# A change to a kernel

A Trainium2 kernel in raw Bass. Each change is traced through the code before it is run; then its result is given, and at the end why.

## The inputs

From the reference program:

~~~python
D_MODEL = 1024
BATCH = 1
SEQ = 256
DEPTH = 2
PLE_DIM = 256
ROPE_THETA = 500000.0
NORM_EPS = 1e-6
Q_BLOCK = 128
DA_HEADS = 4
DA_DQK = 64
DA_DV = 2 * DA_DQK
DA_ROT = DA_DQK // 4
SSD_HEADS = 8
SSD_HEADDIM = 64
SSD_DINNER = SSD_HEADS * SSD_HEADDIM
SSD_GROUPS = 2
SSD_DSTATE = 128
SSD_CONV = 4
SSD_CHUNK = 128
SSD_CONV_DIM = SSD_DINNER + 2 * SSD_GROUPS * SSD_DSTATE
GLA_HEADS = 4
GLA_DK = 64
GLA_DV = 128
GLA_GATE_RANK = 16
GLA_GATE_NORMALIZER = 16.0
GLA_CHUNK = 64
DA_WIDTH = DA_HEADS * DA_DV
GLA_WIDTH = GLA_HEADS * GLA_DV
MIX_WIDTH = DA_WIDTH + SSD_DINNER + GLA_WIDTH
D_FF = -(-8 * D_MODEL // (3 * 256)) * 256
IN_SIZES = (
    DA_HEADS * 2 * DA_DQK,
    DA_HEADS * 2 * DA_DQK,
    DA_WIDTH,
    SSD_DINNER,
    SSD_CONV_DIM,
    SSD_HEADS,
    GLA_HEADS * GLA_DK,
    GLA_HEADS * GLA_DK,
    GLA_WIDTH,
    GLA_WIDTH,
    GLA_GATE_RANK,
)
IN_COLS = sum(IN_SIZES)
IN_SPLITS = tuple(int(v) for v in np.cumsum(IN_SIZES)[:-1])
DEPTH_2 = 1
def setup_inputs(seed=0):
    out = dict(first_inputs(seed))
    for name, value in second_inputs(seed + 1).items():
        if name != "x":
            out[name + "_2"] = value
    return out
def setup_inputs(seed=0):
    import zlib
    import numpy as np
    out = dict(_drawn_inputs(seed))
    spreads = {}
    factors = {'da_q_norm': 3.383,
     'da_k_norm': 4.221,
     'da_lambda_q1': 2.843,
     'da_sub_norm': 3.709,
     'ssd_norm': 2.718,
     'gla_b_gate': 5.251,
     'gla_norm': 3.696,
     'norm1_g_2': 3.499,
     'hg_lower_bounds_2': 3.283,
     'hg_norm_g_2': 5.91,
     'conv_b_2': 3.985,
     'lru_b_r_2': 8.0,
     'lru_b_i_2': 7.051,
     'norm2_g_2': 3.295,
     'b_group_2': 4.441,
     'b_router_2': 5.323,
     'final_g_2': 2.818}
    for name, (base, spread) in spreads.items():
        noise = np.random.default_rng([zlib.crc32(name.encode()), seed]).standard_normal(out[name].shape)
        drawn = base * np.exp(spread * noise) if base else spread * noise
        out[name] = __import__('jax').numpy.asarray(drawn.astype(out[name].dtype))
    for name, factor in factors.items():
        out[name] = (out[name] * factor).astype(out[name].dtype)
    return out
~~~

## The kernel

This version passes the check below. Parts that the changes do not touch are left out, as marked.

~~~python
import math
from contextlib import ExitStack
import concourse.bass as bass
from concourse import mybir
import numpy as np
F32 = mybir.dt.float32
I32 = mybir.dt.int32
ACT = mybir.ActivationFunctionType
ALU = mybir.AluOpType
AX = mybir.AxisListType
P = 128
D = 1024
KD = D // P
SEQ = 256
NT = SEQ // P
DEPTH = 2
# ... lines 17 to 23 left out
GLA_H, GLA_DK, GLA_DV, GLA_C, GLA_RANK = 4, 64, 128, 64, 16
# ... lines 25 to 29 left out
NM = 16
# ... lines 31 to 33 left out
NG, EPG = 4, 8
NE = NG * EPG
# ... lines 36 to 40 left out
LEVELS = [64, 32, 16, 8, 4, 2, 1]
# ... lines 42 to 52 left out
    + [tile for i in range(N_LEVELS) for tile in [(("lev", i), 2)] + [(("unit", u), 1) for u in UNITS_AFTER[i]]]
# ... lines 54 to 60 left out
    for layer in range(DEPTH):
# ... lines 62 to 69 left out
ROWS1 = 58
CP1 = dict(an=0, fn=8, cw=16, cb=48, gb=56)
CP2 = dict(n1=0, lb=8, cw=16, cb=48, br=56, bi=64, lam=72)
BC1 = dict(gq=(0, 64), gk=(64, 64), lq1=(128, 64), lk1=(192, 64), lq2=(256, 64), lk2=(320, 64),
           gsub=(384, 128), dtb=(512, 8), alog=(520, 8), dsk=(528, 8), ssdn=(536, 512), glan=(1048, 128))
# ... lines 75 to 125 left out
def program(nc, d, out):
# ... lines 127 to 139 left out
    with ExitStack() as ctx:
# ... lines 141 to 143 left out
        def sem(name):
            if name not in sems:
                sems[name] = ctx.enter_context(nc.semaphore(name))
            return sems[name]
        ring = sb("weights", [P, NB, SLOT])
        h = sb("h", [P, NT, D])
        hmeta = sb("h_meta", [P, D])
# ... lines 151 to 154 left out
        prow1 = mix[:, 0, 0:P]
        prow2 = mix[:, 0, P:2 * P]
        cp1 = sb("cp1", [P, DEPTH * ROWS1])
        cp2 = sb("cp2", [P, 80])
        gw2 = sb("gw2", [GLA_RANK, DEPTH, 256])
        wrt = sb("wrt", [P, KD, NG + NE])
        ident = sb("ident", [P, P])
        tri = sb("tri", [P, P])
# ... lines 163 to 165 left out
        lev = sb("lev", [P, 8, P])
        xi = sb("xi", [P, P], I32)
        xs_ = sb("xs_", [P, P], I32)
        xf = sb("xf", [P, P])
        pos = sb("pos", [P, NT], I32)
        posf = sb("posf", [P, NT])
        ang = sb("ang", [P, NT, 8])
        angk = sb("angk", [P, NT, 8])
        angi = sb("angi", [P, NT, 8], I32)
        cos = sb("cos", [P, NT, 8])
        passes = sb("passes", [P, 1], I32)
        place_i = sb("place_i", [P, SL], I32)
        sin = sb("sin", [P, NT, 8])
        frq = sb("frq", [P, 8])
        st1 = sb("st1", [P, 64])
        st2 = sb("st2", [P, 64])
        mhalf = sb("mhalf", [P, 64])
# ... lines 183 to 239 left out
        gb = c.take(KD, SEQ)
# ... lines 241 to 249 left out
        S = c.take(2, HG_H, P)
# ... lines 251 to 277 left out
        def bc1v(layer, name):
            o, n = BC1[name]
            return bc[:, layer * NBC1 + o:layer * NBC1 + o + n]
        def bc2v(name):
            o, n = BC2[name]
            return bc[:, o:o + n]
# ... lines 284 to 288 left out
            def next(self, name, by=1):
                self.seen[name] = self.seen.get(name, 0) + by
                return self.seen[name]
# ... lines 292 to 305 left out
        def _(sp):
# ... lines 307 to 356 left out
            sp.wait_ge(sem("xn_ready"), 2 * DEPTH + 3)
# ... lines 358 to 360 left out
        def _(g):
            n = Counts()
            g.memset(ident[:, :], 0.0).then_inc(sem("g_zero"), 1)
# ... lines 364 to 371 left out
            g.affine_select(out=ident[:, :], in_=ident[:, :], compare_op=ALU.not_equal, fill=1.0, base=0,
                            pattern=[[-1, P]], channel_multiplier=1).then_inc(sem("masks"), 1)
            g.affine_select(out=tri[:, :], in_=ones[:, :], compare_op=ALU.is_ge, fill=0.0, base=0,
                            pattern=[[1, P]], channel_multiplier=-1).then_inc(sem("masks"), 1)
            g.affine_select(out=tri64[:, :], in_=tri64[:, :], compare_op=ALU.is_ge, fill=0.0, base=0,
                            pattern=[[1, P]], channel_multiplier=-1).then_inc(sem("masks"), 1)
            g.affine_select(out=neg[:, :], in_=neg[:, :], compare_op=ALU.is_ge, fill=-1e30, base=0,
                            pattern=[[-1, P]], channel_multiplier=1).then_inc(sem("masks"), 1)
            g.iota(xi[:, :], pattern=[[1, P]], base=0, channel_multiplier=0).then_inc(sem("iotas"), 1)
            g.iota(xs_[:, :], pattern=[[0, P]], base=0, channel_multiplier=1).then_inc(sem("iotas"), 1)
            g.iota(place_i[:, :], pattern=[[1, SL]], base=0, channel_multiplier=0).then_inc(sem("iotas"), 1)
# ... lines 383 to 419 stand in the diff
                    g.wait_ge(sem("layer_done"), n.next("layer_done"))
                g.memset(kz[:, :, :], 0.0)
# ... lines 422 to 428 left out
                rsqrt(2)
                g.wait_ge(sem("ptm_free"), n.next("ptm_free"))
# ... lines 431 to 439 stand in the diff
                g.wait_ge(sem("w_ready"), n.next("w_ready"))
                if i:
                    g.wait_ge(psum_full(TILE["lev", i - 1] + 1), fills(TILE["lev", i - 1] + 1))
# ... lines 443 to 451 left out
        def _(pe):
# ... lines 453 to 476 left out
            def transposes(tile, src, cols, q=P):
                b = claim(tile)
                for j, at in enumerate(cols):
                    ins = nc.tensor.transpose(b[:, q * j:q * j + q], src[0:q, at:at + P], ident[0:q, 0:q])
# ... lines 481 to 503 left out
            pe.wait_ge(sem("rows_loaded"), 16 * 17)
            pe.wait_ge(sem("masks"), 4)
            for i, (src, r) in enumerate(((prow1, DEPTH * ROWS1), (prow2, 80))):
                b = claim(i)
                nc.tensor.transpose(b[:, 0:r], src[0:r, :], ident[0:r, 0:r]).then_inc(psum_full(i), 1)
            ch = 0
            for layer in range(DEPTH):
# ... lines 511 to 513 left out
                for i in range(4):
                    pe.wait_ge(psum_free(T("n1") + i), fills(T("n1") + i))
# ... lines 516 to 596 left out
                    pe.wait_ge(sem("bc_loaded"), 16 * 27)
# ... lines 598 to 733 left out
            for i in range(N_LEVELS):
# ... lines 735 to 740 left out
                for t in range(NT):
                    tile = TILE["lev", i] + t
# ... lines 743 to 768 left out
            for i, name in enumerate(("lr_r", "lr_i")):
# ... lines 770 to 795 left out
            pe.wait_ge(sem("merged_ready"), n.next("merged_ready"))
            ch = rows_out(TILE["wo2"], ch, KD, lambda k, t: mTt[:, k, P * t:P * t + P], True)
            pe.wait_ge(sem("xn_ready"), n.next("xn_ready"))
# ... lines 799 to 805 stand in the diff
                    ins = mm(b[:, 64 * t:64 * t + NG + NE], xT[:, k, NM + P * t:NM + P * t + P], wrt[:, k, :], start=(k == 0), stop=(k == KD - 1))
            ins.then_inc(psum_full(TILE["rt"]), 1)
            assert ch == N_LOADS, (ch, N_LOADS)
            pe.wait_ge(sem("chosen_ready"), n.next("chosen_ready"))
            b = claim(TILE["rk"])
            mm(b[:, 0:NE], tri[:, :], chosen[:, 0, :], start=True, stop=True)
            mm(b[:, NE:2 * NE], tri[:, :], chosen[:, 1, :], start=True, stop=False)
# ... lines 813 to 823 left out
            def pair(n):
# ... lines 825 to 834 left out
                for t in range(NT):
                    ins = nc.tensor.transpose(psum[2][:, P * t:P * t + P], pickw[:, t, :], ident[:, :])
# ... lines 837 to 878 left out
        def _(act):
            n = Counts()
# ... lines 881 to 891 stand in the diff
                    for t in range(NT):
                        copy(tm[:, t, col:col + 512], T(name) + t, psum[(T(name) + t) % NPS][:, :], func)
                if layer:
                    act.wait_ge(sem("arena_free"), n.next("arena_free"))
                tokens("q", 0)
# ... lines 897 to 902 stand in the diff
                act.wait_ge(sem("conv_sum"), n.next("conv_sum"))
                act.activation(cx[:, :, :], cx[:, :, :], ACT.Silu).then_inc(sem("conv_ready"), 1)
# ... lines 905 to 907 left out
                act.activation(s8[:, 6:8, 0:8], s8[:, 6:8, 0:8], ACT.Exp, scale=-1.0).then_inc(sem("act_step"), 1)
                act.wait_ge(sem("act_step"), n.next("act_step"))
                act.activation(s8[:, 6:8, 0:8], s8[:, 6:8, 0:8], ACT.Ln, bias=1.0).then_inc(sem("softplus_ln"), 1)
                act.activation(s8[:, 8, 0:8], bc1v(layer, "alog"), ACT.Exp).then_inc(sem("softplus_ln"), 1)
# ... lines 912 to 930 left out
                act.activation(gtmp, gtmp, ACT.Exp, scale=-1.0).then_inc(sem("act_step"), 1)
# ... lines 932 to 937 left out
                act.activation(enb, gcum, ACT.Exp, scale=-1.0)
# ... lines 939 to 963 left out
            act.activation(kT, fT, ACT.Sigmoid, scale=-1.0).then_inc(sem("act_step"), 1)
# ... lines 965 to 988 left out
            for i in range(N_LEVELS):
                if i < len(LEVELS):
# ... lines 991 to 993 left out
                    act.activation(wlev, wlev, ACT.Exp, scale=-1.0).then_inc(sem("w_ready"), 1)
# ... lines 995 to 1007 left out
            act.activation(s8[:, 20, 0:8], s8[:, 20, 0:8], ACT.Exp, scale=-1.0).then_inc(sem("act_step"), 1)
# ... lines 1009 to 1011 left out
            act.activation(th, ra, ACT.Tanh, scale=-1.0).then_inc(sem("act_step"), 1)
# ... lines 1013 to 1015 left out
            act.activation(iu[:, :, NM:], iu[:, :, NM:], ACT.Tanh, scale=math.sqrt(2 / math.pi)).then_inc(sem("gelu_tanh"), 1)
# ... lines 1017 to 1037 left out
        def _(v):
            n = Counts()
            TT, TS, STT = nc.vector.tensor_tensor, nc.vector.tensor_scalar, nc.vector.scalar_tensor_tensor
            def bank(tile):
                return psum[tile % NPS]
            def rsqrt(cols, width):
                TS(st1[:, 0:cols], st1[:, 0:cols], 1.0 / width, EPS, ALU.mult, ALU.add).then_inc(sem("power_asked"), 1)
                v.wait_ge(sem("power_done"), n.next("power_done"))
            def norm_rows(layer_gain=None, gain_row=None, meta=False):
                for t in range(NT):
                    nc.vector.tensor_tensor_reduce(out=xn[:, t, :], in0=h[:, t, :], in1=h[:, t, :], scale=1.0, scalar=0.0,
                                                        op0=ALU.mult, op1=ALU.add, accum_out=st1[:, t:t + 1]).then_inc(sem("dve_step"), 1)
                    v.wait_ge(sem("dve_step"), n.next("dve_step"))
                if meta:
                    v.memset(st1[:, 2:3], 1.0).then_inc(sem("dve_step"), 1)
                    v.wait_ge(sem("dve_step"), n.next("dve_step"))
                    nc.vector.tensor_tensor_reduce(out=mflat[0:NM, 0:D], in0=hmeta[0:NM, :], in1=hmeta[0:NM, :], scale=1.0, scalar=0.0,
                                                        op0=ALU.mult, op1=ALU.add, accum_out=st1[0:NM, 2:3]).then_inc(sem("dve_step"), 1)
                    v.wait_ge(sem("dve_step"), n.next("dve_step"))
                rsqrt(3 if meta else 2, D)
                if meta:
                    TS(hmeta[0:NM, :], hmeta[0:NM, :], st2[0:NM, 2:3], None, ALU.mult).then_inc(sem("dve_step"), 1)
                    v.wait_ge(sem("dve_step"), n.next("dve_step"))
                for t in range(NT):
                    ins = TS(xn[:, t, :], h[:, t, :], st2[:, t:t + 1], None, ALU.mult)
                    if gain_row is not None:
                        ins.then_inc(sem("dve_step"), 1)
                        v.wait_ge(sem("dve_step"), n.next("dve_step"))
# ... lines 1066 to 1069 left out
                        ins.then_inc(sem("dve_step"), 1)
                        v.wait_ge(sem("dve_step"), n.next("dve_step"))
            def norm_evac(tile, gain):
                for t in range(NT):
                    for half in range(2):
# ... lines 1075 to 1080 left out
                        else:
                            TT(dst, src, gain[:, 4 * half:4 * half + 4].unsqueeze(2).to_broadcast([P, 4, P]), ALU.mult).then_inc(psum_free(k), 1)
            def add_rows(tile):
                for i in range(4):
                    k = tile + i
                    dst = h[:, i // 2, 512 * (i % 2):512 * (i % 2) + 512]
# ... lines 1087 to 1128 stand in the diff
            for layer in range(DEPTH):
                T = lambda name: TILE[name, layer]
# ... lines 1131 to 1136 stand in the diff
                qk = [tm[:, t, 0:1024].rearrange("p (h d) -> p h d", d=DQK) for t in range(NT)]
                for t in range(NT):
                    TT(xn[:, t, :], tm[:, t, 0:1024], tm[:, t, 0:1024], ALU.mult).then_inc(sem("dve_step"), 1)
                    v.wait_ge(sem("dve_step"), n.next("dve_step"))
                    nc.vector.reduce_sum(st1[:, 16 * t:16 * t + 16], xn[:, t, :].rearrange("p (h d) -> p h d", d=DQK), axis=AX.X).then_inc(sem("dve_step"), 1)
                    v.wait_ge(sem("dve_step"), n.next("dve_step"))
                rsqrt(32, DQK)
                for t in range(NT):
                    TT(qk[t], qk[t], st2[:, 16 * t:16 * t + 16].unsqueeze(2).to_broadcast([P, 16, DQK]), ALU.mult).then_inc(sem("dve_step"), 1)
                    v.wait_ge(sem("dve_step"), n.next("dve_step"))
                    for i, name in enumerate(("gq", "gk")):
                        TT(qk[t][:, 8 * i:8 * i + 8, :], qk[t][:, 8 * i:8 * i + 8, :],
                                bc1v(layer, name).unsqueeze(1).to_broadcast([P, 8, DQK]), ALU.mult).then_inc(sem("dve_step"), 1)
                        v.wait_ge(sem("dve_step"), n.next("dve_step"))
                    x1, x2 = qk[t][:, :, 0:8], qk[t][:, :, 8:16]
                    c_ = cos[:, t, :].unsqueeze(1).to_broadcast([P, 16, 8])
                    s_ = sin[:, t, :].unsqueeze(1).to_broadcast([P, 16, 8])
                    r = [xn[:, t, 128 * i:128 * i + 128].rearrange("p (h d) -> p h d", d=8) for i in range(4)]
                    TT(r[0], x1, c_, ALU.mult).then_inc(sem("dve_step"), 1)
                    v.wait_ge(sem("dve_step"), n.next("dve_step"))
                    TT(r[1], x2, s_, ALU.mult).then_inc(sem("dve_step"), 1)
                    v.wait_ge(sem("dve_step"), n.next("dve_step"))
                    TT(r[2], x2, c_, ALU.mult).then_inc(sem("dve_step"), 1)
                    v.wait_ge(sem("dve_step"), n.next("dve_step"))
                    TT(r[3], x1, s_, ALU.mult).then_inc(sem("dve_step"), 1)
                    v.wait_ge(sem("dve_step"), n.next("dve_step"))
                    TT(x1, r[0], r[1], ALU.subtract).then_inc(sem("dve_step"), 1)
                    v.wait_ge(sem("dve_step"), n.next("dve_step"))
# ... lines 1165 to 1169 left out
                        ins.then_inc(sem("dve_step"), 1)
                        v.wait_ge(sem("dve_step"), n.next("dve_step"))
# ... lines 1172 to 1179 left out
                for m in range(KD):
                    TS(cx[:, m, :], xbc[:, m, 0:SEQ], cpl[:, 16 + m:17 + m], cpl[:, 48 + m:49 + m], ALU.mult, ALU.add).then_inc(sem("dve_step"), 1)
                    v.wait_ge(sem("dve_step"), n.next("dve_step"))
                    for j in range(1, CONV):
                        STT(cx[:, m, :], xbc[:, m, j:j + SEQ], cpl[:, 16 + 8 * j + m:17 + 8 * j + m], cx[:, m, :], ALU.mult, ALU.add).then_inc(sem("dve_step"), 1)
                        v.wait_ge(sem("dve_step"), n.next("dve_step"))
# ... lines 1186 to 1188 left out
                dtb = bc1v(layer, "dtb").unsqueeze(1).to_broadcast([P, NT, 8])
                TT(dtr, dtr, dtb, ALU.add).then_inc(sem("dt_ready"), 1)
                v.wait_ge(sem("dt_ready"), n.next("dt_ready"))
                for i in range(2):
                    nc.vector.tensor_tensor_reduce(out=s8[:, 9:11, :].rearrange("p a b -> p (a b)"), in0=bc1v(layer, f"lq{i + 1}"),
                                                        in1=bc1v(layer, f"lk{i + 1}"), scale=1.0, scalar=0.0, op0=ALU.mult,
                                                        op1=ALU.add, accum_out=s8[:, 5, i:i + 1]).then_inc(sem("dve_step"), 1)
                    v.wait_ge(sem("dve_step"), n.next("dve_step"))
                v.sem_inc(sem("lam_dots"), 1)
                v.wait_ge(sem("lam_exp"), n.next("lam_exp"))
                lam = s8[:, 4, 2:3]
                TT(lam, s8[:, 4, 0:1], s8[:, 4, 1:2], ALU.subtract).then_inc(sem("dve_step"), 1)
                v.wait_ge(sem("dve_step"), n.next("dve_step"))
                TS(lam, lam, lambda_init(layer), None, ALU.add).then_inc(sem("dve_step"), 1)
                v.wait_ge(sem("dve_step"), n.next("dve_step"))
                v.wait_ge(sem("softplus_ln"), n.next("softplus_ln", 2))
                TS(dtr, dtr, 0.0, None, ALU.max).then_inc(sem("dve_step"), 1)
                v.wait_ge(sem("dve_step"), n.next("dve_step"))
                TT(dtr, dtr, s8[:, 6:8, 0:8], ALU.add).then_inc(sem("dve_step"), 1)
                v.wait_ge(sem("dve_step"), n.next("dve_step"))
                dA = s8[:, 2:4, 0:8]
                STT(dA, dtr, -1.0, s8[:, 8, 0:8].unsqueeze(1).to_broadcast([P, NT, 8]), ALU.mult, ALU.mult).then_inc(sem("dve_step"), 1)
                v.wait_ge(sem("dve_step"), n.next("dve_step"))
                v.sem_inc(sem("da_ready"), 1)
                for t in range(NT):
                    o = P * t
                    for i in range(4):
# ... lines 1216 to 1219 left out
                        if t:
                            TS(dst[:, :, 0:P], src[:, :, 0:P], DQK ** -0.5, None, ALU.mult).then_inc(sem("dve_step"), 1)
                            v.wait_ge(sem("dve_step"), n.next("dve_step"))
                        STT(dst[:, :, o:o + P], src[:, :, o:o + P], DQK ** -0.5,
                            neg[:, :].unsqueeze(1).to_broadcast([P, 2, P]), ALU.mult, ALU.add).then_inc(psum_free(k), 1)
                        v.wait_ge(psum_free(k), fills(k))
                    nc.vector.reduce_max(s8[:, 9, 0:8], sc[t], axis=AX.X).then_inc(sem("dve_step"), 1)
                    v.wait_ge(sem("dve_step"), n.next("dve_step"))
                    TT(sc[t], sc[t], s8[:, 9, 0:8].unsqueeze(2).to_broadcast([P, 8, o + P]), ALU.subtract).then_inc(sem("scores_ready"), 1)
# ... lines 1229 to 1237 left out
                for t in range(NT):
# ... lines 1239 to 1241 left out
                    nc.vector.reduce_sum(s8[:, 10, 0:8], s_, axis=AX.X).then_inc(sem("dve_step"), 1)
                    v.wait_ge(sem("dve_step"), n.next("dve_step"))
                    nc.vector.reciprocal(s8[:, 10, 0:8], s8[:, 10, 0:8]).then_inc(sem("dve_step"), 1)
                    v.wait_ge(sem("dve_step"), n.next("dve_step"))
                    TS(s8[:, 10, 4:8], s8[:, 10, 4:8], lam, None, ALU.mult).then_inc(sem("dve_step"), 1)
                    v.wait_ge(sem("dve_step"), n.next("dve_step"))
                    TT(s_, s_, s8[:, 10, 0:8].unsqueeze(2).to_broadcast([P, 8, nk]), ALU.mult).then_inc(sem("dve_step"), 1)
                    v.wait_ge(sem("dve_step"), n.next("dve_step"))
# ... lines 1250 to 1264 left out
                        TT(sq, dd, dd, ALU.mult).then_inc(sem("dve_step"), 1)
                        v.wait_ge(sem("dve_step"), n.next("dve_step"))
                        nc.vector.reduce_sum(st1[:, per * t:per * t + per], sq.rearrange("p (h d) -> p h d", d=width), axis=AX.X).then_inc(sem("dve_step"), 1)
                        v.wait_ge(sem("dve_step"), n.next("dve_step"))
# ... lines 1269 to 1271 left out
                        TT(dd, dd, st2[:, per * t:per * t + per].unsqueeze(2).to_broadcast([P, per, width]), ALU.mult).then_inc(sem("dve_step"), 1)
                        v.wait_ge(sem("dve_step"), n.next("dve_step"))
                        STT(dd, dd, factor, gain, ALU.mult, ALU.mult).then_inc(sem("dve_step"), 1)
                        v.wait_ge(sem("dve_step"), n.next("dve_step"))
                k = T("cumc")
                v.wait_ge(psum_full(k), fills(k))
                nc.vector.tensor_copy(s8[:, 11:13, 0:8], bank(k)[:, 0:32].rearrange("p (t e) -> p t e", t=2)[:, :, 0:8]).then_inc(sem("dve_step"), 1)
                v.wait_ge(sem("dve_step"), n.next("dve_step"))
# ... lines 1280 to 1290 left out
                                ins.then_inc(sem("dve_step"), 1)
                                v.wait_ge(sem("dve_step"), n.next("dve_step"))
# ... lines 1293 to 1302 left out
                    TT(xdt[:, t, :].rearrange("p (h d) -> p h d", d=SSD_P), x3, s8[:, t, 0:8].unsqueeze(2).to_broadcast([P, 8, SSD_P]), ALU.mult).then_inc(sem("dve_step"), 1)
                    v.wait_ge(sem("dve_step"), n.next("dve_step"))
                TT(xdte.rearrange("p a (b d) -> p (a b) d", d=SSD_P), xdt[:, 0, :].rearrange("p (h d) -> p h d", d=SSD_P),
                        s8[:, 13, 8:16].unsqueeze(2).to_broadcast([P, 8, SSD_P]), ALU.mult).then_inc(sem("dve_step"), 1)
                v.wait_ge(sem("dve_step"), n.next("dve_step"))
# ... lines 1308 to 1311 left out
                        TT(dd, dd, cbm[:, 2 * t + gg, :].unsqueeze(1).to_broadcast([P, 4, P]), ALU.mult).then_inc(sem("dve_step"), 1)
# ... lines 1313 to 1325 left out
                TS(gtmp, gtmp, 1.0 / 16.0, None, ALU.mult).then_inc(sem("dve_step"), 1)
# ... lines 1327 to 1334 left out
                TT(gtmp.rearrange("p j (c t) -> p (j c) t", t=GLA_C), c3[:, :, GLA_C - 1:GLA_C].to_broadcast([P, 8, GLA_C]), c3, ALU.subtract).then_inc(sem("dve_step"), 1)
                v.wait_ge(sem("dve_step"), n.next("dve_step"))
                v.sem_inc(sem("gcum_ready"), 1)
                for t in range(NT):
# ... lines 1339 to 1341 left out
                    TT(y3, x3, bc1v(layer, "dsk").unsqueeze(2).to_broadcast([P, 8, SSD_P]), ALU.mult).then_inc(sem("dve_step"), 1)
# ... lines 1343 to 1349 left out
                TT(xdt[:, 1, :].rearrange("p (h d) -> p h d", d=SSD_P), bank(k)[:, :].rearrange("p (h d) -> p h d", d=SSD_P),
                           s8[:, 14, 0:8].unsqueeze(2).to_broadcast([P, 8, SSD_P]), ALU.mult).then_inc(psum_free(k), 1)
# ... lines 1352 to 1363 left out
                STT(qd, gqk[:, 0:2, :], GLA_DK ** -0.5, eb, ALU.mult, ALU.mult).then_inc(sem("dve_step"), 1)
# ... lines 1365 to 1379 left out
                for cc in range(3):
                    k = T("gst") + cc
                    v.wait_ge(psum_full(k), fills(k))
                    for j in range(2):
                        for par in range(2):
                            lo = 64 * par
                            ins = STT(Sh[lo:lo + 64, cc + 1, j, P * par:P * par + P], Sh[lo:lo + 64, cc, j, P * par:P * par + P],
# ... lines 1387 to 1393 left out
                for par in range(2):
                    k = T("gat") + par
                    v.wait_ge(psum_full(k), fills(k))
                    for t in range(NT):
                        ins = TT(attm[:, t, par:4:2, :], bank(k)[:, 256 * t:256 * t + 256].rearrange("p (j l) -> p j l", j=2),
                                 tri64[:, :].unsqueeze(1).to_broadcast([P, 2, P]), ALU.mult)
# ... lines 1400 to 1409 left out
                head_norm(lambda t: mix[:, t, 1024:1536], 8, GLA_DV, bc1v(layer, "glan").unsqueeze(1).to_broadcast([P, 4, GLA_DV]), 1.0)
# ... lines 1411 to 1435 left out
                    TT(h[:, i // 2, o:o + 512], h[:, i // 2, o:o + 512], s_, ALU.add).then_inc(sem("dve_step"), 1)
                    v.wait_ge(sem("dve_step"), n.next("dve_step"))
# ... lines 1438 to 1444 stand in the diff
            v.wait_ge(psum_full(k), fills(k))
            TT(xT[:, 0:8, 0:NM], bank(k)[:, 0:P].rearrange("p (k t) -> p k t", k=8),
                    cp2[:, 0:8].unsqueeze(2).to_broadcast([P, 8, NM]), ALU.mult).then_inc(psum_free(k), 1)
            TT(s8[:, 16, 0:4], cp2[:, 8:12], cp2[:, 12:16], ALU.subtract).then_inc(sem("lbd_ready"), 1)
            v.wait_ge(sem("lbd_ready"), n.next("lbd_ready"))
            v.wait_ge(sem("lb_sig"), n.next("lb_sig"))
            TS(s8[:, 18, 0:4], s8[:, 17, 0:4], -1.0, 1.0, ALU.mult, ALU.add).then_inc(sem("dve_step"), 1)
            v.wait_ge(sem("dve_step"), n.next("dve_step"))
            v.wait_ge(sem("f_sig"), n.next("f_sig"))
            oml = s8[:, 18, 0:4].unsqueeze(2).to_broadcast([P, 4, NTOK])
# ... lines 1455 to 1458 left out
            TT(fT, fT, s8[:, 17, 0:4].unsqueeze(2).to_broadcast([P, 4, NTOK]), ALU.add).then_inc(sem("f_ready"), 1)
# ... lines 1460 to 1468 left out
            TT(fT[:, :, 0:NM], Gm[:, :, NM - 1:NM].to_broadcast([P, 4, NM]), Gm, ALU.subtract).then_inc(sem("dve_step"), 1)
            v.wait_ge(sem("dve_step"), n.next("dve_step"))
            TT(klev[:, :, 0:P], G[:, :, P - 1:P].to_broadcast([P, 4, P]), G[:, :, 0:P], ALU.subtract).then_inc(sem("dve_step"), 1)
# ... lines 1472 to 1488 left out
            def level_diff(i):
                b2 = 2 * LEVELS[i]
                gv = g2.rearrange("p (n b) -> p n b", b=b2)
                TT(w2.rearrange("p (n b) -> p n b", b=b2), gv,
                          gv[:, :, b2 // 2 - 1:b2 // 2].to_broadcast([P, 1024 // b2, b2]), ALU.subtract).then_inc(sem("diff_ready"), 1)
                v.wait_ge(sem("diff_ready"), n.next("diff_ready"))
            level_diff(0)
            for i in range(len(LEVELS) + 1):
                if i < len(LEVELS):
# ... lines 1498 to 1519 left out
            for hh in range(HG_H):
                STT(S[:, 1, hh, :], S[:, 0, hh, :], wlev[:, hh, P - 1:P], S[:, 1, hh, :], ALU.mult, ALU.add).then_inc(sem("dve_step"), 1)
# ... lines 1522 to 1536 left out
            for t in range(NT):
                o3 = oa[:, t, :].rearrange("p (h d) -> p h d", d=P)
                TT(o3, o3, st2[:, 4 * t:4 * t + 4].unsqueeze(2).to_broadcast([P, 4, P]), ALU.mult).then_inc(sem("dve_step"), 1)
                v.wait_ge(sem("dve_step"), n.next("dve_step"))
                TT(oa[:, t, :], oa[:, t, :], bc2v("hgn"), ALU.mult).then_inc(sem("dve_step"), 1)
# ... lines 1542 to 1550 left out
            for m in range(KD):
                TS(xc[:, m, :], lx[:, m, 0:NTOK], cp2[:, 16 + m:17 + m], cp2[:, 48 + m:49 + m], ALU.mult, ALU.add).then_inc(sem("dve_step"), 1)
                v.wait_ge(sem("dve_step"), n.next("dve_step"))
                for j in range(1, CONV):
                    STT(xc[:, m, :], lx[:, m, j:j + NTOK], cp2[:, 16 + 8 * j + m:17 + 8 * j + m], xc[:, m, :], ALU.mult, ALU.add).then_inc(sem("dve_step"), 1)
# ... lines 1556 to 1691 left out
            cnt, np_ = s8[:, 19, 0:1], s8[:, 20, 0:1]
# ... lines 1693 to 1751 left out
~~~

## The check

Each version is built for the chip and then run in the instruction-level simulator with its race detector on. The run must end, and the outputs must be finite and agree with the reference within bounds. A version can fail by a data race, a semaphore race, a deadlock, NaN or inf, wrong values, a read of memory that it has not written, or a refusal by the build. The simulator fills memory that was never written with NaN and refuses most reads of bytes that still belong to an earlier tile. The race detector takes semaphore waits and drains, with what follows from them, as order. Queue order serves between TensorE's matmuls and transposes, except in the row-tile case below; on another engine it does not order a compute instruction's write after an earlier compute instruction's read, whatever the distance. It also counts as data races, when nothing orders them, two engines on one PSUM bank and 32-partition quadrant, reads included; two matmuls from different row tiles of one tiling mode into one bank and quadrant; and two Pool instructions in which different Q7 cores both read or both write the same 16 partitions, the cores being counted from each operand's start partition. A wait on an engine's compute instruction covers its earlier compute instructions. Most reads of SBUF or PSUM bytes last written under another tensor's name are refused, padding included.

## Change 1, to the kernel above

~~~diff
--- before.py
+++ after.py
@@ -383,37 +383,10 @@
             for i in range(8):
                 g.memset(frq[:, i:i + 1], float(np.float32(ROPE_THETA) ** np.float32(-2.0 * i / ROT)))
             g.memset(mhalf[:, :], -0.5).then_inc(sem("consts"), 1)
-            for layer in range(DEPTH):
-                r0 = ROWS1 * layer
-                for name, key, cnt in (("an", "attn_norm", 8), ("fn", "ffn_norm", 8), ("cb", "ssd_conv_b", 8), ("gb", "gla_b_gate", 2)):
-                    g.dma_start(prow1[r0 + CP1[name]:r0 + CP1[name] + cnt, :],
-                                d[key][layer].rearrange("(c p) -> c p", p=P)).then_inc(sem("rows_loaded"), 16)
-                g.dma_start(prow1[r0 + 16:r0 + 48, :],
-                            d["ssd_conv_w"][layer].rearrange("j (c p) -> (j c) p", p=P)).then_inc(sem("rows_loaded"), 16)
-            for name, key, cnt in (("n1", "norm1_g_2", 8), ("cb", "conv_b_2", 8), ("br", "lru_b_r_2", 8),
-                                   ("bi", "lru_b_i_2", 8), ("lam", "lru_lambda_2", 8)):
-                g.dma_start(prow2[CP2[name]:CP2[name] + cnt, :],
-                            d[key][0].rearrange("(c p) -> c p", p=P)).then_inc(sem("rows_loaded"), 16)
-            g.dma_start(prow2[16:48, :], d["conv_w_2"][0].rearrange("j (c p) -> (j c) p", p=P)).then_inc(sem("rows_loaded"), 16)
-            g.dma_start(prow2[8:16, :], d["hg_lower_bounds_2"].rearrange("j (c p) -> (j c) p", p=P)).then_inc(sem("rows_loaded"), 16)
-            g.dma_start(pos[:, :], d["positions"][0].rearrange("(t p) -> p t", p=P),
-                        allow_slow_non_contiguous=True).then_inc(sem("bc_loaded"), 16)
-            for layer in range(DEPTH):
-                for name, key in (("gq", "da_q_norm"), ("gk", "da_k_norm"), ("lq1", "da_lambda_q1"), ("lk1", "da_lambda_k1"),
-                                  ("lq2", "da_lambda_q2"), ("lk2", "da_lambda_k2"), ("gsub", "da_sub_norm"),
-                                  ("dtb", "ssd_dt_bias"), ("alog", "ssd_a_log"), ("dsk", "ssd_d"), ("ssdn", "ssd_norm"),
-                                  ("glan", "gla_norm")):
-                    g.dma_start(bc1v(layer, name), d[key][layer].partition_broadcast(P)).then_inc(sem("bc_loaded"), 16)
-                g.dma_start(gw2[:, layer, :], d["gla_w_gate2"][layer]).then_inc(sem("bc_loaded"), 16)
-            g.dma_start(hmeta[0:NM, :], d["meta_tokens_2"]).then_inc(sem("bc2_loaded"), 16)
-            g.dma_start(wrt[:, :, 0:NG], d["w_group_2"][0].rearrange("(k p) n -> p k n", p=P),
-                        allow_slow_non_contiguous=True).then_inc(sem("bc2_loaded"), 16)
-            for q in range(NG):
-                g.dma_start(wrt[:, :, NG + EPG * q:NG + EPG * q + EPG], d["w_router_2"][0, q].rearrange("(k p) n -> p k n", p=P),
-                            allow_slow_non_contiguous=True).then_inc(sem("bc2_loaded"), 16)
             def rsqrt(cols):
                 g.wait_ge(sem("power_asked"), n.next("power_asked"))
                 g.tensor_tensor(st2[:, 0:cols], st1[:, 0:cols], mhalf[:, 0:cols], ALU.pow).then_inc(sem("power_done"), 1)
+            g.wait_ge(sem("consts"), 1)
             for layer in range(DEPTH):
                 rsqrt(2)
                 if layer:
@@ -431,9 +404,9 @@
                 g.dma_start(ptm[:, :, :], d["p"][layer, 0].rearrange("(t p) n -> p t n", p=P)).then_inc(sem("p_loaded"), 16)
             g.wait_ge(sem("layer_done"), n.next("layer_done"))
             for name, key in (("hgn", "hg_norm_g_2"), ("n2", "norm2_g_2"), ("bg", "b_group_2")):
-                g.dma_start(bc2v(name), d[key][0].partition_broadcast(P)).then_inc(sem("bc2_loaded"), 16)
-            g.dma_start(bc2v("fin"), d["final_g_2"].partition_broadcast(P)).then_inc(sem("bc2_loaded"), 16)
-            g.dma_start(bc2v("brt"), d["b_router_2"][0].rearrange("g e -> (g e)").partition_broadcast(P)).then_inc(sem("bc2_loaded"), 16)
+                g.dma_start(bc2v(name), d[key][0].partition_broadcast(P)).then_inc(sem("late_rows_loaded"), 16)
+            g.dma_start(bc2v("fin"), d["final_g_2"].partition_broadcast(P)).then_inc(sem("late_rows_loaded"), 16)
+            g.dma_start(bc2v("brt"), d["b_router_2"][0].rearrange("g e -> (g e)").partition_broadcast(P)).then_inc(sem("late_rows_loaded"), 16)
             g.memset(lx[:, :, 0:CONV - 1], 0.0).then_inc(sem("zeros"), 1)
             rsqrt(3)
             for i in range(len(LEVELS)):
@@ -799,7 +772,8 @@
             norm_turns(TILE["m2"], xn)
             for i in range(4):
                 pe.wait_ge(psum_free(TILE["m2"] + i), fills(TILE["m2"] + i))
-            pe.wait_ge(sem("bc2_loaded"), 16 * 11)
+            pe.wait_ge(sem("route_weights_loaded"), 16 * 6)
+            pe.wait_ge(sem("late_rows_loaded"), 16 * 5)
             b = claim(TILE["rt"])
             for t in range(NT):
                 for k in range(KD):
@@ -881,11 +855,36 @@
             def copy(dst, tile, src, func=ACT.Copy, **kw):
                 act.wait_ge(psum_full(tile), fills(tile))
                 act.activation(dst, src, func, **kw).then_inc(psum_free(tile), 1)
+            for layer in range(DEPTH):
+                r0 = ROWS1 * layer
+                for name, key, cnt in (("an", "attn_norm", 8), ("fn", "ffn_norm", 8), ("cb", "ssd_conv_b", 8), ("gb", "gla_b_gate", 2)):
+                    act.dma_start(prow1[r0 + CP1[name]:r0 + CP1[name] + cnt, :],
+                                d[key][layer].rearrange("(c p) -> c p", p=P)).then_inc(sem("rows_loaded"), 16)
+                act.dma_start(prow1[r0 + 16:r0 + 48, :],
+                            d["ssd_conv_w"][layer].rearrange("j (c p) -> (j c) p", p=P)).then_inc(sem("rows_loaded"), 16)
+            for name, key, cnt in (("n1", "norm1_g_2", 8), ("cb", "conv_b_2", 8), ("br", "lru_b_r_2", 8),
+                                   ("bi", "lru_b_i_2", 8), ("lam", "lru_lambda_2", 8)):
+                act.dma_start(prow2[CP2[name]:CP2[name] + cnt, :],
+                            d[key][0].rearrange("(c p) -> c p", p=P)).then_inc(sem("rows_loaded"), 16)
+            act.dma_start(prow2[16:48, :], d["conv_w_2"][0].rearrange("j (c p) -> (j c) p", p=P)).then_inc(sem("rows_loaded"), 16)
+            act.dma_start(prow2[8:16, :], d["hg_lower_bounds_2"].rearrange("j (c p) -> (j c) p", p=P)).then_inc(sem("rows_loaded"), 16)
+            act.dma_start(pos[:, :], d["positions"][0].rearrange("(t p) -> p t", p=P),
+                        allow_slow_non_contiguous=True).then_inc(sem("bc_loaded"), 16)
+            for layer in range(DEPTH):
+                for name, key in (("gq", "da_q_norm"), ("gk", "da_k_norm"), ("lq1", "da_lambda_q1"), ("lk1", "da_lambda_k1"),
+                                  ("lq2", "da_lambda_q2"), ("lk2", "da_lambda_k2"), ("gsub", "da_sub_norm"),
+                                  ("dtb", "ssd_dt_bias"), ("alog", "ssd_a_log"), ("dsk", "ssd_d"), ("ssdn", "ssd_norm"),
+                                  ("glan", "gla_norm")):
+                    act.dma_start(bc1v(layer, name), d[key][layer].partition_broadcast(P)).then_inc(sem("bc_loaded"), 16)
+                act.dma_start(gw2[:, layer, :], d["gla_w_gate2"][layer]).then_inc(sem("bc_loaded"), 16)
+            act.dma_start(hmeta[0:NM, :], d["meta_tokens_2"]).then_inc(sem("route_weights_loaded"), 16)
+            act.dma_start(wrt[:, :, 0:NG], d["w_group_2"][0].rearrange("(k p) n -> p k n", p=P),
+                        allow_slow_non_contiguous=True).then_inc(sem("route_weights_loaded"), 16)
+            for q in range(NG):
+                act.dma_start(wrt[:, :, NG + EPG * q:NG + EPG * q + EPG], d["w_router_2"][0, q].rearrange("(k p) n -> p k n", p=P),
+                            allow_slow_non_contiguous=True).then_inc(sem("route_weights_loaded"), 16)
             for i, (dst, r) in enumerate(((cp1, DEPTH * ROWS1), (cp2, 80))):
                 copy(dst[:, :], i, psum[i][:, 0:r])
-            act.wait_ge(sem("angle_ready"), n.next("angle_ready"))
-            act.activation(sin[:, :, :], ang[:, :, :], ACT.Sin).then_inc(sem("sin_done"), 1)
-            act.activation(cos[:, :, :], ang[:, :, :], ACT.Sin, scale=0.5).then_inc(sem("sin_done"), 1)
             for layer in range(DEPTH):
                 T = lambda name: TILE[name, layer]
                 def tokens(name, col, func=ACT.Copy):
@@ -897,6 +896,10 @@
                 tokens("k", 512)
                 copy(lrT[0:GLA_RANK, :], T("lr"), psum[T("lr") % NPS][0:GLA_RANK, 0:SEQ])
                 copy(s8[:, 0:2, 0:8], T("dt"), psum[T("dt") % NPS][:, 0:16].rearrange("p (t e) -> p t e", t=2))
+                if layer == 0:
+                    act.wait_ge(sem("angle_ready"), n.next("angle_ready"))
+                    act.activation(sin[:, :, :], ang[:, :, :], ACT.Sin).then_inc(sem("sin_done"), 1)
+                    act.activation(cos[:, :, :], ang[:, :, :], ACT.Sin, scale=0.5).then_inc(sem("sin_done"), 1)
                 for i in range(4):
                     b = psum[(T("xbc") + i) % NPS]
                     copy(xbc[:, 2 * i:2 * i + 2, CONV - 1:], T("xbc") + i, b[:, :].rearrange("p (m t) -> p m t", m=2))
@@ -1087,42 +1090,6 @@
                     v.wait_ge(psum_full(k), fills(k))
                     TT(dst, dst, bank(k)[:, :], ALU.add).then_inc(psum_free(k), 1)
                     v.wait_ge(psum_free(k), fills(k))
-            v.wait_ge(sem("iotas"), n.next("iotas", 3))
-            TT(xi[:, :], xi[:, :], xs_[:, :], ALU.bitwise_xor).then_inc(sem("dve_step"), 1)
-            v.wait_ge(sem("dve_step"), n.next("dve_step"))
-            nc.vector.tensor_copy(xf[:, :], xi[:, :]).then_inc(sem("dve_step"), 1)
-            v.wait_ge(sem("dve_step"), n.next("dve_step"))
-            v.wait_ge(sem("masks"), 4)
-            TT(xf[:, :], xf[:, :], tri[:, :], ALU.mult).then_inc(sem("dve_step"), 1)
-            v.wait_ge(sem("dve_step"), n.next("dve_step"))
-            for i, b in enumerate(LEVELS):
-                TS(lev[:, i, :], xf[:, :], float(b), None, ALU.is_ge).then_inc(sem("dve_step"), 1)
-                v.wait_ge(sem("dve_step"), n.next("dve_step"))
-                STT(lev[:, i, :], xf[:, :], float(2 * b), lev[:, i, :], ALU.is_lt, ALU.mult).then_inc(sem("dve_step"), 1)
-                v.wait_ge(sem("dve_step"), n.next("dve_step"))
-            nc.vector.tensor_copy(lev[:, 7, :], ident[:, :]).then_inc(sem("dve_step"), 1)
-            v.wait_ge(sem("dve_step"), n.next("dve_step"))
-            v.wait_ge(sem("bc_loaded"), 16 * 27)
-            v.wait_ge(sem("consts"), 1)
-            nc.vector.tensor_copy(posf[:, :], pos[:, :]).then_inc(sem("dve_step"), 1)
-            v.wait_ge(sem("dve_step"), n.next("dve_step"))
-            TT(ang[:, :, :], posf[:, :].unsqueeze(2).to_broadcast([P, NT, 8]), frq[:, :].unsqueeze(1).to_broadcast([P, NT, 8]), ALU.mult).then_inc(sem("dve_step"), 1)
-            v.wait_ge(sem("dve_step"), n.next("dve_step"))
-            TS(angk[:, :, :], ang[:, :, :], 1.0 / (2 * math.pi), None, ALU.mult).then_inc(sem("dve_step"), 1)
-            v.wait_ge(sem("dve_step"), n.next("dve_step"))
-            TS(angk[:, :, :], angk[:, :, :], 12582912.0, None, ALU.add).then_inc(sem("dve_step"), 1)
-            v.wait_ge(sem("dve_step"), n.next("dve_step"))
-            TS(angk[:, :, :], angk[:, :, :], 12582912.0, None, ALU.subtract).then_inc(sem("dve_step"), 1)
-            v.wait_ge(sem("dve_step"), n.next("dve_step"))
-            for part in (6.28125, 0.0019350051879882812, 3.0199158e-07):
-                STT(ang[:, :, :], angk[:, :, :], -part, ang[:, :, :], ALU.mult, ALU.add).then_inc(sem("dve_step"), 1)
-                v.wait_ge(sem("dve_step"), n.next("dve_step"))
-            TS(ang[:, :, :], ang[:, :, :], 3.1415925, -3.1415925, ALU.min, ALU.max).then_inc(sem("angle_ready"), 1)
-            v.wait_ge(sem("sin_done"), n.next("sin_done", 2))
-            TT(cos[:, :, :], cos[:, :, :], cos[:, :, :], ALU.mult).then_inc(sem("dve_step"), 1)
-            v.wait_ge(sem("dve_step"), n.next("dve_step"))
-            TS(cos[:, :, :], cos[:, :, :], -2.0, 1.0, ALU.mult, ALU.add).then_inc(sem("dve_step"), 1)
-            v.wait_ge(sem("dve_step"), n.next("dve_step"))
             v.wait_ge(sem("x_loaded"), 16)
             v.wait_ge(psum_free(0), fills(0))
             v.wait_ge(psum_free(1), fills(1))
@@ -1131,6 +1098,43 @@
                 cpl = cp1[:, ROWS1 * layer:ROWS1 * layer + ROWS1]
                 norm_rows()
                 norm_evac(T("n1"), cpl[:, 0:8])
+                if layer == 0:
+                    v.wait_ge(sem("iotas"), n.next("iotas", 3))
+                    TT(xi[:, :], xi[:, :], xs_[:, :], ALU.bitwise_xor).then_inc(sem("dve_step"), 1)
+                    v.wait_ge(sem("dve_step"), n.next("dve_step"))
+                    nc.vector.tensor_copy(xf[:, :], xi[:, :]).then_inc(sem("dve_step"), 1)
+                    v.wait_ge(sem("dve_step"), n.next("dve_step"))
+                    v.wait_ge(sem("masks"), 4)
+                    TT(xf[:, :], xf[:, :], tri[:, :], ALU.mult).then_inc(sem("dve_step"), 1)
+                    v.wait_ge(sem("dve_step"), n.next("dve_step"))
+                    for i, b in enumerate(LEVELS):
+                        TS(lev[:, i, :], xf[:, :], float(b), None, ALU.is_ge).then_inc(sem("dve_step"), 1)
+                        v.wait_ge(sem("dve_step"), n.next("dve_step"))
+                        STT(lev[:, i, :], xf[:, :], float(2 * b), lev[:, i, :], ALU.is_lt, ALU.mult).then_inc(sem("dve_step"), 1)
+                        v.wait_ge(sem("dve_step"), n.next("dve_step"))
+                    nc.vector.tensor_copy(lev[:, 7, :], ident[:, :]).then_inc(sem("dve_step"), 1)
+                    v.wait_ge(sem("dve_step"), n.next("dve_step"))
+                    v.wait_ge(sem("bc_loaded"), 16 * 27)
+                    v.wait_ge(sem("consts"), 1)
+                    nc.vector.tensor_copy(posf[:, :], pos[:, :]).then_inc(sem("dve_step"), 1)
+                    v.wait_ge(sem("dve_step"), n.next("dve_step"))
+                    TT(ang[:, :, :], posf[:, :].unsqueeze(2).to_broadcast([P, NT, 8]), frq[:, :].unsqueeze(1).to_broadcast([P, NT, 8]), ALU.mult).then_inc(sem("dve_step"), 1)
+                    v.wait_ge(sem("dve_step"), n.next("dve_step"))
+                    TS(angk[:, :, :], ang[:, :, :], 1.0 / (2 * math.pi), None, ALU.mult).then_inc(sem("dve_step"), 1)
+                    v.wait_ge(sem("dve_step"), n.next("dve_step"))
+                    TS(angk[:, :, :], angk[:, :, :], 12582912.0, None, ALU.add).then_inc(sem("dve_step"), 1)
+                    v.wait_ge(sem("dve_step"), n.next("dve_step"))
+                    TS(angk[:, :, :], angk[:, :, :], 12582912.0, None, ALU.subtract).then_inc(sem("dve_step"), 1)
+                    v.wait_ge(sem("dve_step"), n.next("dve_step"))
+                    for part in (6.28125, 0.0019350051879882812, 3.0199158e-07):
+                        STT(ang[:, :, :], angk[:, :, :], -part, ang[:, :, :], ALU.mult, ALU.add).then_inc(sem("dve_step"), 1)
+                        v.wait_ge(sem("dve_step"), n.next("dve_step"))
+                    TS(ang[:, :, :], ang[:, :, :], 3.1415925, -3.1415925, ALU.min, ALU.max).then_inc(sem("angle_ready"), 1)
+                    v.wait_ge(sem("sin_done"), n.next("sin_done", 2))
+                    TT(cos[:, :, :], cos[:, :, :], cos[:, :, :], ALU.mult).then_inc(sem("dve_step"), 1)
+                    v.wait_ge(sem("dve_step"), n.next("dve_step"))
+                    TS(cos[:, :, :], cos[:, :, :], -2.0, 1.0, ALU.mult, ALU.add).then_inc(sem("dve_step"), 1)
+                    v.wait_ge(sem("dve_step"), n.next("dve_step"))
                 for i in range(2):
                     v.wait_ge(psum_free(T("q") + i), fills(T("q") + i))
                     v.wait_ge(psum_free(T("k") + i), fills(T("k") + i))
@@ -1438,7 +1442,8 @@
                 v.sem_inc(sem("layer_done"), 1)
                 if layer == 0:
                     v.sem_inc(sem("arena_free"), 1)
-            v.wait_ge(sem("bc2_loaded"), 16 * 11)
+            v.wait_ge(sem("route_weights_loaded"), 16 * 6)
+            v.wait_ge(sem("late_rows_loaded"), 16 * 5)
             norm_rows(meta=True)
             norm_evac(TILE["m1"], cp2[:, 0:8])
             k = TILE["mm"]
~~~

### Trace

**Step 1. Hunks in order.**
- Pool: 17 `rows_loaded`, 27 `bc_loaded` and 6 `bc2_loaded` DMAs leave; `g.wait_ge(sem("consts"), 1)` is added after the definition of `rsqrt`.
- Pool tail: five DMAs into `bc2v(...)` now increment `late_rows_loaded`.
- PE: the wait `bc2_loaded >= 176` becomes `route_weights_loaded >= 96` and `late_rows_loaded >= 80`.
- ACT head: the removed DMAs appear on `act`, writing `prow1`, `prow2`, `pos`, `bc`, `gw2`, `hmeta`, `wrt`; the Sin pair leaves.
- ACT layer 0: the Sin pair returns after the copies of `q`, `k`, `lr`, `dt`.
- DVE: the setup block (`xi`, `xf`, `lev`, `posf`, `ang`, `angk`, `cos`) moves behind `norm_evac(T("n1"), ...)` of layer 0.
- DVE tail: the same split of the wait as on PE.

**Step 2. Counts of the DMA semaphores.**
- `rows_loaded`: each layer gives 4 + 1 = 5, so 10; then 5 + 1 + 1 = 7. The total is 17, and PE waits for `16 * 17`.
- `bc_loaded`: `pos` gives 1, and each layer gives 12 + 1 = 13, so 1 + 26 = 27. DVE and PE wait for `16 * 27`.
- `route_weights_loaded`: `hmeta` 1, group weights 1, `NG` = 4 router loads, so 6, value 96.
- `late_rows_loaded`: hgn, n2, bg, fin, brt, so 5, value 80.

Every wait asks for the full total, so no partial completion of several DMAs in flight can satisfy one early. All increments of each semaphore come from one engine. The old name `bc2_loaded` has no increment left. Both printed waits on it are replaced; whether a left-out line waits on it cannot be seen.

**Step 3. Destinations of the row loads.** Do the concurrent DMAs overlap? In `prow1`, layer 0 covers 0-8, 8-16, 16-48, 48-56, 56-58; layer 1 starts at 58 and ends at 116, which is `DEPTH * ROWS1`. In `prow2`: 0-8, 8-16, 16-48, 48-56, 56-64, 64-72, 72-80. The ranges are disjoint and fill exactly what the two transposes read. PE waits on `rows_loaded` and `masks` before the transposes, so the move to another issuing engine leaves no unguarded read.

**Step 4. Are these DMAs legal from ACT?** The Trainium skill's DMA page ties casts and accumulation to GpSimd, and plain copies may issue from ACT. No moved line accumulates. A cast would need differing dtypes: `pos` is `I32`, and the others appear to be float tiles. The declarations of `d` are left out, so the dtype match cannot be read directly. The sizes are small: the widest case, `wrt` with `q` fixed, has 128 x 8 short runs over 16 engines, 64 per engine. For `pos`, 128 x 2 single elements make 16 per engine. Both are far below 65,535.

**Step 5. The new Pool wait.** Formerly DVE waited on `consts` before its first `power_asked`, which ordered the read of `mhalf`. Now the first `power_asked` comes before the DVE wait. Does Pool read `mhalf` unordered against its own memset? `g.wait_ge(sem("consts"), 1)` stands before `for layer in range(DEPTH)`, so the memset is complete before `g.tensor_tensor(st2..., mhalf...)`. The increment sits on an earlier Pool instruction, so the wait cannot block for ever.

**Step 6. First norm without the setup block.** `norm_rows()` reads `h` behind `x_loaded`, and `norm_evac` reads `cpl` from `cp1`. `v.wait_ge(psum_free(0), fills(0))` and the same for tile 1 still stand before the layer loop, and those increments are on ACT's copies into `cp1` and `cp2`. ACT reaches those copies after only issuing DMAs; PE fills tiles 0 and 1 once the rows have landed. No cycle arises.

What of `kz`, cleared by Pool after the first `rsqrt(2)`, which now runs earlier relative to the setup? DVE asks for that power after tiles 0 and 1 are freed, so the transposes have finished reading `prow1` and `prow2` in `mix`. The setup buffers are each their own `sb(...)` tensors, so an arena write cannot meet them. Lines 422 to 428 are left out.

**Step 7. Can ACT and DVE wait on each other?** DVE after `norm_evac` needs `iotas` 3, `masks` 4, `bc_loaded` 432 and `consts` 1. All come from Pool's opening instructions and ACT's opening DMAs. It reaches `angle_ready` without any PE or ACT compute, then stops at `sin_done` 2.

ACT reaches the Sin pair after `q` (2 tiles), `k` (2), `lr` and `dt`. These need PE fills, which need `xT` from `norm_evac`, already done by DVE. The banks matter too: a claim needs the tile eight earlier freed. The norm tiles were freed by DVE, and ACT frees `q` and `k` itself. Only a tile that DVE evacuates after the setup, standing eight places before `dt`, could block; that would have to be one filled before `q`. Such tiles precede DVE's moved block. The tile order in lines 42 to 52 is left out, but ACT's printed order runs q, k, lr, dt, xbc, so the chain ends at `dt`. ACT's wait for `angle_ready` is met by DVE alone.

**Step 8. Semaphore values there.** `angle_ready` gets one increment, and ACT takes `n.next` once under `if layer == 0`. `sin_done` gets two, and DVE takes by 2 once. `iotas` is taken once. `dve_step` stays on one engine, each increment followed by its wait. Nothing doubles in layer 1.

**Step 9. Readers that leaned on the early setup.** `cos` and `sin` are read in the rotary part, after the block, with `sin_done` waited and `cos` finished by two `dve_step` waits. `neg` is read by DVE after its `masks` wait. `bc1v` gains are read after the `bc_loaded` wait. ACT's read of `bc1v(layer, "alog")` follows its ACT work on `s8[:, 6:8]`, which ACT makes from the values DVE prepares at `dt_ready`; the exact wait is in lines 905 to 907, left out and unchanged. DVE raises `dt_ready` after its own `bc_loaded` wait. `gw2` has PE's own wait at line 596. `lev` is used only in the second part.

**Step 10. Late rows against `bc1v`.** The bc2 rows share `bc`. Pool issues them after the last `layer_done`, which DVE raises after it waited for all 27 `bc_loaded` loads, so ACT's earlier writes are complete. `hmeta` and `wrt` are first read behind the 96 waits, in `norm_rows(meta=True)` and in the `rt` matmuls. The move from Pool to ACT therefore opens no write-write gap.

**Step 11. Weighing.** No printed line yields a race, a missing writer or a cycle. The riskiest new access is Pool's read of `mhalf`, closed by `g.wait_ge(sem("consts"), 1)`; next is ACT's wait inside layer 0, closed because DVE reaches `angle_ready` without ACT's later copies. The residue is the unseen tile order, a possible leftover `bc2_loaded` wait and the input dtypes. The forecast is a pass.

Verdict before the run: it passes the check (chance of passing: 87 in 100).

### Result

The version passed the check.

## Why change 1 passed

A near version failed with a data race:

~~~text
RaceCondition: Single-core race (core 0)
READ(mhalf) without proper synchronization with prior op WRITE(mhalf) which is Pool instruction #27, but this READ is only synchronized with Pool instructions through #15.
Prior Instruction I-370 :  PL Memset out=[dt.float32@mhalf_set:[[64, 128], [1, 64]]] mode=Const constant=3204448256  update:S[consts]++1
Current Instruction I-372 :  PL TensorTensor wait:S[power_asked]>=1 out=[dt.float32@st2_set:[[64, 128], [1, 2]]] in=[dt.float32@st1_set:[[64, 128], [1, 2]], dt.float32@mhalf_set:[[64, 128], [1, 2]]] op=AluOpType.pow  update:S[power_done]++1
~~~

From that version to this one (the hunks that bear on the fault; 4 others are left out):

~~~diff
--- before.py
+++ after.py
@@ -387,4 +387,5 @@
                 g.wait_ge(sem("power_asked"), n.next("power_asked"))
                 g.tensor_tensor(st2[:, 0:cols], st1[:, 0:cols], mhalf[:, 0:cols], ALU.pow).then_inc(sem("power_done"), 1)
+            g.wait_ge(sem("consts"), 1)
             for layer in range(DEPTH):
                 rsqrt(2)
~~~

The delicate place is the Pool read of `mhalf` in `rsqrt`. Queue order on Pool does not by itself order that read after the Pool memset.

In the kernel before the change, DVE passed `v.wait_ge(sem("consts"), 1)` before its first `power_asked`. Pool's wait on `power_asked` therefore carried the memset's completion. The change moves that DVE wait behind `norm_evac` of layer 0, so the first `power_asked` no longer carries it.

The near version shows the gap. I-370, the memset that updates `consts`, is Pool instruction #27. I-372, the `pow` over `mhalf`, waits only for `power_asked` and is synchronized with Pool only through #15. That order comes likely from PE's `masks` wait, by way of ACT and DVE.

Here `g.wait_ge(sem("consts"), 1)` stands before the layer loop, so the read waits for the memset's own completion. The rule is the detector's, as the message and the check state it: semaphore waits and drains give order, and Pool queue order is not enough.

The other four differing hunks are not printed. They may hold the split of `bc2_loaded` into 6 and 5 loads with full-total waits. The near version stopped at the `mhalf` race, so its run says nothing about them.

DVE reaches `angle_ready` after `norm_evac` with no further PE or ACT compute.

On a chip. No chip run of this version is shown, and a pass in the simulator leaves that open.

The trace in hindsight. Step 5 decided it: it found the lost order between the `mhalf` memset and the first `pow`, and closed it with Pool's own `consts` wait. Step 9 gives a wrong line number: the PE wait on `bc_loaded` is line 597, since lines 516 to 596 are left out before it. This does not touch the verdict. The recount holds: 17, 27, 6 and 5 DMAs, hence 272, 432, 96 and 80.

Step 7's "the tile eight earlier" is a guess, since the value of `NPS` and the tile order are not printed. Step 4's dtypes, step 6's `kz` placement and step 9's `alog` wait also rest partly on left-out lines. For the simulator, the pass settles the doubts about a leftover `bc2_loaded` wait and about a cycle around `angle_ready`.

To carry over. When a block holding a semaphore wait moves later on one engine, list every other engine's access that got its order through that wait, the producer engine's own later reads included, and find the wait that now orders each.
